# Two transformer layers with attention mixers, squared-ReLU MLPs and RMS normalisation

A Trainium2 kernel in Tile, and a series of changes to it. Each change is traced through the code, then its result is given.

The kernel first records every operation through `Sched.op`, which derives dependencies from the boxes each operand reads and writes, and then a list scheduler in `run` orders the operations for the five engines. SBUF tensors made by `sb` are placed in 35 blocks of 1024 words plus one of 512, and PSUM tensors in eight banks, under per-stream quotas set by `limit` and a reserve that holds back tensors of the next phase. The printed matrix products split each fp32 operand into a high part `H` and a remainder `L` and sum three products in PSUM. Activations for the matmuls stay resident in `XH` and `XL`, `norm_x` refills them between sublayers, and `mlp` accumulates its down products into eight `[128, 1024]` tiles. `attn1` computes attention per head pair with a maximum-subtracted softmax, and `final` normalises the second MLP, adds the residual and stores the output.

## The inputs

The reference program's inputs, by name, type and shape:

~~~text
x: float32 [1, 1024, 1024]
p: float32 [1, 1, 1024, 256]
positions: int32 [1, 1024]
attn_norm: float32 [1, 1024]
w_in: float32 [1, 1024, 1968]
gla_gate_w2: float32 [1, 16, 256]
gla_gate_b: float32 [1, 256]
gla_out_norm: float32 [1, 128]
mla_q_norm: float32 [1, 256]
mla_w_uq: float32 [1, 256, 768]
mla_kv_norm: float32 [1, 128]
mla_w_ukv: float32 [1, 128, 1024]
qk_norm_q: float32 [1, 96]
qk_norm_k: float32 [1, 96]
w_out: float32 [1, 1024, 1024]
mlp_norm: float32 [1, 1024]
w_mlp_up: float32 [1, 1024, 4096]
w_mlp_down: float32 [1, 4096, 1024]
ple_norm: float32 [1, 1024]
w_ple_gate: float32 [1, 1024, 1024]
b_ple_gate: float32 [1, 1024]
w_ple_proj: float32 [1, 256, 1024]
g_mix_pre_2: float32 [1, 1024]
w_in_2: float32 [1, 1024, 3328]
b_in_2: float32 [1, 3328]
w_pool_2: float32 [1, 4, 128, 128]
pool_scale_2: float32 [1, 512]
attn_sinks_2: float32 [1, 8]
w_branch_pool_2: float32 [1, 512, 1024]
w_branch_attn_2: float32 [1, 512, 1024]
w_out_2: float32 [1, 1024, 1024]
g_mix_post_2: float32 [1, 1024]
g_mlp_pre_2: float32 [1, 1024]
w_up_2: float32 [1, 1024, 4096]
w_down_2: float32 [1, 4096, 1024]
g_mlp_post_2: float32 [1, 1024]
~~~

## The kernel

This version passes the check below. Parts that the changes do not touch are left out, as marked.

~~~python
import heapq
from contextlib import ExitStack
import numpy as np
import concourse.bass as bass
import concourse.tile as tile
from concourse import mybir
F32 = mybir.dt.float32
F32R = mybir.dt.float32r
BF16 = mybir.dt.bfloat16
I32 = mybir.dt.int32
U8 = mybir.dt.uint8
AF = mybir.ActivationFunctionType
ALU = mybir.AluOpType
AX = mybir.AxisListType
BLOCK = 1024
NBLOCK = 35
EXTRA = 512
KEEP = 256
BANKS = 8
BYTES = {F32: 4, F32R: 4, BF16: 2, I32: 4, U8: 1}
TABLE = {
    AF.Exp: "natural_log_exp_and_others",
# ... lines 23 to 26 left out
class View:
    __slots__ = ("t", "steps", "box", "_ap")
    def __init__(self, t, steps=(), box=None):
        self.t = t
        self.steps = steps
        self.box = box if box is not None else tuple((0, n) for n in t.shape)
        self._ap = None
# ... lines 34 to 49 left out
    def re(self, pat, **kw):
        return View(self.t, self.steps + (("re", pat, kw),), self.box)
    def cast(self, dt):
        return View(self.t, self.steps + (("cast", dt),), self.box)
    def bc(self, shape):
        return View(self.t, self.steps + (("bc", shape),), self.box)
    def pb(self, shape):
        return View(self.t, self.steps + (("pb", shape),), self.box)
    def un(self, axis):
        return View(self.t, self.steps + (("un", axis),), self.box)
    def ap(self, base):
# ... lines 61 to 76 left out
    def shape(self):
        if self._ap is None:
            self._ap = self.ap(self.t.base(None))
        return self._ap.shape
    @property
    def n(self):
        r = 1
        for x in self.shape[1:]:
            r *= x
        return r
    @property
    def psum(self):
        return self.t.kind == "ps"
    def real(self):
        return self.ap(self.t.base(self.t.addr))
class Ten(View):
    __slots__ = ("sch", "kind", "shp", "dt", "name", "stream", "addr", "size", "acc",
                 "left", "first", "keep", "fixed", "end")
    def __init__(self, sch, kind, shape, dt, name, stream, keep=False, fixed=None):
        self.sch = sch
        self.kind = kind
# ... lines 98 to 124 left out
    def shape(self):
        return self.shp
    def base(self, addr):
# ... lines 128 to 133 left out
        if self.kind == "sb":
# ... lines 135 to 138 left out
            else:
                hold, off, _ = addr
                a = hold.tile()[0:self.shp[0], off:off + words]
# ... lines 142 to 153 left out
def overlap(a, b):
    return all(x[0] < y[1] and y[0] < x[1] for x, y in zip(a, b))
def covers(a, b):
    return all(x[0] <= y[0] and y[1] <= x[1] for x, y in zip(a, b))
# ... lines 158 to 161 left out
    def __init__(self, n):
        self.free = [(0, n)]
# ... lines 164 to 198 left out
class Hold:
    def __init__(self, pool, words, dt):
        self.pool = pool
        self.words = words
        self.dt = dt
        self.ap = None
    def tile(self):
        if self.ap is None:
            self.ap = self.pool.tile([128, self.words], self.dt, tag="b", name="b")
        return self.ap
class Blocks:
# ... lines 210 to 248 left out
    def give(self, addr, n):
# ... lines 250 to 252 left out
        if self.used[i] == 0:
            self.clock += 1
            self.when[i] = self.clock
    def room(self, t):
        cls = (t.dt == F32R, t.size <= 64)
        return sum(w - u for (_, w), u, c in zip(self.pools, self.used, self.cls) if u == 0 or c[0] == cls[0])
class Stream:
    def __init__(self, s, name):
        self.s = s
        self.name = name
    def __enter__(self):
        self.old = self.s.stream
        self.s.stream = self.name
    def __exit__(self, *a):
        self.s.stream = self.old
class Clock:
    TICK = 10240 / 3
    NEED = 3120.0
    SPAN = 1700.0
    MARGIN = 500.0
    COLD = 3400.0
    DENSE = (2.2, 1.5)
    HOW = 1
    WANT = 1.0
    def __init__(self):
        self.k = 0
        self.count = 0.0
        self.fast = False
        self.seg = []
# ... lines 282 to 287 left out
    def run(self, t, cost, cols):
        e = self.step(t, cost, cols)
        self.seg.append((t, e, cols))
        return e
# ... lines 292 to 318 left out
class Sched:
    XLAT = 150.0
    SLAT = 127.0
    PATIENCE = 12000.0
    RESERVE = 9000
    WINDOW = 24
# ... lines 325 to 339 left out
    def perm(self, ap, name):
        t = Ten(self, "fix", tuple(ap.shape), ap.dtype, name, self.stream, True, ap)
        return t
    def sb(self, shape, dt=F32, name="t", keep=False):
        t = Ten(self, "sb", shape, dt, name, self.stream, keep)
        self.tens.append(t)
        return t
    def ps(self, shape, name="ps"):
        t = Ten(self, "ps", shape, F32, name, self.stream)
        self.tens.append(t)
        return t
    def fix(self, ap, name):
        t = Ten(self, "dram", tuple(ap.shape), ap.dtype, name, self.stream, True, ap)
        return t
    def on(self, stream):
        return Stream(self, stream)
    def limit(self, **kw):
        q = dict(self._q)
        for k, v in kw.items():
            q[tuple(k.split("_")) if "_" in k else k] = v
        self._q = q
    def op(self, eng, cost, emit, reads, writes, nbytes=0, table=None, cols=0.0):
        reads = list(reads) + self.after
        o = Op()
        o.i = len(self.ops)
        o.eng = eng
        o.cost = cost
        o.emit = emit
        o.bytes = nbytes
        o.stream = self.stream
        o.prio = o.i + self.bias
        o.quota = self._q
        o.table = table
        o.cols = cols
        o.phase = self.phase
        o.outs = []
        o.news = []
        o.label = self.label
        deps = {}
        tens = {}
        for v in reads:
            t = v.t
            tens[id(t)] = t
            if t.kind in ("sb", "ps") and t.first is None:
                raise RuntimeError(f"read of unwritten {t.name}")
            for (p, box, w) in t.acc:
                if w and overlap(box, v.box):
                    deps[p.i] = True
        for v in writes:
            t = v.t
            tens[id(t)] = t
            if t.first is None:
                t.first = o
                if t.kind in ("sb", "ps"):
                    o.news.append(t)
            keepacc = []
            for e in t.acc:
                (p, box, w) = e
                if overlap(box, v.box):
                    deps.setdefault(p.i, w)
                    if covers(v.box, box):
                        continue
                keepacc.append(e)
            t.acc = keepacc
        for v in reads:
            v.t.acc.append((o, v.box, False))
        for v in writes:
            v.t.acc.append((o, v.box, True))
        for t in tens.values():
            if t.first is not None and t.first is not o:
                deps.setdefault(t.first.i, None)
        deps.pop(o.i, None)
        o.deps = deps
        o.tens = list(tens.values())
        for t in o.tens:
            t.left += 1
        self.ops.append(o)
        return o
    def run(self, verbose=False):
# ... lines 419 to 434 left out
        for o in ops:
            for d in o.deps:
                ops[d].outs.append(o)
        engs = ["PE", "ACT", "DVE", "POOL", "SP"]
        free = {e: 0.0 for e in engs}
        heaps = {e: [] for e in engs}
# ... lines 441 to 446 left out
        def avail(o):
            if o.ready <= t:
                heapq.heappush(heaps[o.eng], (o.prio, o.i))
            else:
                heapq.heappush(future[o.eng], (o.ready, o.prio, o.i))
        for o in ops:
            if o.nleft == 0:
                avail(o)
        def can(o):
            if o.phase > minp[0]:
                if o.phase > minp[0] + 1:
                    return False
                for x in o.news:
                    if x.kind == "sb" and sp["sb"].room(x) < o.quota.get("reserve", self.RESERVE) + x.size:
                        return False
                    if x.kind == "ps":
                        f = o.quota.get("floor", 0)
                        if sum(max(0, a + m - max(a, f)) for a, m in sp["ps"].free) < 2 + x.size:
                            return False
            taken = []
            ok = True
            for x in o.news:
                k = (x.stream, x.kind)
                q = o.quota.get(k)
                lst = order[k]
                p = ptr[k]
                pend = 0
                n = 0
                while lst[p] is not x:
                    if lst[p].addr is None and all(lst[p] is not y for y, _ in taken):
                        pend += lst[p].size
                        n += 1
                        if n > self.WINDOW:
                            break
                    p += 1
                if n > self.WINDOW or (q is not None and n and live[k] + pend + x.size > q) or \
                        (q is not None and live[k] + x.size > q):
                    ok = False
# ... lines 485 to 661 left out
class Ops:
    def __init__(self, s):
        self.s = s
        self.nc = s.nc
    @staticmethod
    def _v(*xs):
        return [x for x in xs if isinstance(x, View)]
    @staticmethod
    def _r(x):
        return x.real() if isinstance(x, View) else x
    def mm(self, out, pairs, first=True, last=True, chunk=8):
        r = self._r
        nc = self.nc
        n = len(pairs)
        for c0 in range(0, n, chunk):
            part = pairs[c0:c0 + chunk]
            cost = 0.0
            cols = 0.0
            for l, m, *_ in part:
                w, c = m.n, l.n
                cols += w * l.shape[0] / 128.0 * (4 if m.real_dt() == F32 else 0.35 if c <= 64 and w <= 128 else 1)
                if m.real_dt() == F32R:
                    cost += max(w / 2.4, c / 1.2) + 2
                elif m.real_dt() == F32:
                    cost += 2 * max(w / 1.2, c / 1.2) + 5
                else:
                    cost += max(w, 60) / 2.4 + 3
            def emit(part=part, c0=c0):
                for j, (l, m, *d) in enumerate(part):
                    i = c0 + j
                    got = nc.tensor.matmul(r(d[0] if d else out), r(l), r(m), start=(first and i == 0), stop=(last and i == n - 1))
                return got
            reads = []
            for l, m, *_ in part:
                reads += [l, m]
            if not (first and c0 == 0):
                reads.append(out)
            self.s.op("PE", cost, emit, reads, [out], cols=cols)
    def tr(self, out, in_, ident):
        r = self._r
        self.s.op("PE", max(in_.shape[0], in_.n) / 1.2 + 2, lambda: self.nc.tensor.transpose(r(out), r(in_), r(ident)), [in_, ident], [out],
                  cols=2 * in_.shape[0] * in_.shape[0] / 128.0)
    def act(self, out, in_, func, bias=None, scale=None, accum=None):
        r = self._r
        cost = (55 if in_.psum else 95) + in_.n * 0.832 + (93 if accum is not None else 0) + 90 * bool(self._v(bias, scale))
        def emit():
            kw = {}
            if bias is not None:
                kw["bias"] = r(bias)
            if scale is not None:
                kw["scale"] = r(scale)
            if accum is not None:
                kw["accum_out"] = r(accum)
            return self.nc.scalar.activation(out=r(out), in_=r(in_), func=func, **kw)
        self.s.op("ACT", cost, emit, self._v(in_, bias, scale), self._v(out, accum), table=TABLE.get(func))
    def _dve(self, n, fast):
        return 69 + n * (0.52 if fast else 1.042)
    def tt(self, out, a, b, op, eng="DVE"):
        r = self._r
        if eng == "DVE":
            self.s.op("DVE", self._dve(out.n, False),
                      lambda: self.nc.vector.tensor_tensor(out=r(out), in0=r(a), in1=r(b), op=op), [a, b], [out])
        else:
            self.s.op("POOL", (460 if op == ALU.pow else 147 + 1.67 * out.n if any(st[0] == "bc" for st in b.steps) else 124 + 2.15 * out.n),
                      lambda: self.nc.gpsimd.tensor_tensor(out=r(out), in0=r(a), in1=r(b), op=op), [a, b], [out])
    def ts(self, out, a, s1, op0, s2=None, op1=None, eng="DVE"):
        r = self._r
        e = self.nc.vector if eng == "DVE" else self.nc.gpsimd
        def emit():
            kw = {}
            if op1 is not None:
                kw = dict(scalar2=r(s2), op1=op1)
            else:
                kw = dict(scalar2=None)
            return e.tensor_scalar(out=r(out), in0=r(a), scalar1=r(s1), op0=op0, **kw)
        cost = self._dve(out.n, not a.psum) if eng == "DVE" else 100 + 1.0 * out.n
        if self._v(s1, s2):
            cost = cost + 60 * len(self._v(s1, s2)) if eng == "DVE" else 260 + 3.33 * out.n
        self.s.op(eng, cost, emit, self._v(a, s1, s2), [out])
    def stt(self, out, a, s, b, op0, op1):
        r = self._r
        self.s.op("DVE", self._dve(out.n, False) + 60 * isinstance(s, View),
                  lambda: self.nc.vector.scalar_tensor_tensor(out=r(out), in0=r(a), scalar=r(s), in1=r(b), op0=op0, op1=op1),
                  self._v(a, s, b), [out])
    def cp(self, out, a):
        r = self._r
        self.s.op("DVE", self._dve(out.n, not a.psum),
                  lambda: self.nc.vector.tensor_copy(out=r(out), in_=r(a)), [a], [out])
    def red(self, out, a, op):
        r = self._r
        self.s.op("DVE", self._dve(a.n, False),
                  lambda: self.nc.vector.tensor_reduce(out=r(out), in_=r(a), op=op, axis=AX.X), [a], [out])
    def cpred(self, out, mask, data):
        r = self._r
        self.s.op("DVE", self._dve(out.n, False),
                  lambda: self.nc.vector.copy_predicated(out=r(out), mask=r(mask), data=r(data)), [mask, data, out], [out])
    def recip(self, out, a):
        r = self._r
        self.s.op("DVE", 69 + 6.3 * out.n, lambda: self.nc.vector.reciprocal(out=r(out), in_=r(a)), [a], [out])
    def scan(self, out, a, b, init, op0, op1):
        r = self._r
        self.s.op("DVE", self._dve(out.n, False),
                  lambda: self.nc.vector.tensor_tensor_scan(out=r(out), data0=r(a), data1=r(b), initial=init, op0=op0, op1=op1),
                  [a, b], [out])
    def memset(self, out, val, eng="DVE"):
        r = self._r
        e = self.nc.vector if eng == "DVE" else self.nc.gpsimd
        self.s.op(eng, (69 if out.psum else 8) + 0.52 * out.n, lambda: e.memset(r(out), val), [], [out])
    def dma(self, out, in_):
        r = self._r
        n = 1
        for x in out.shape:
            n *= x
        self.s.op("SP", 60.0, lambda: self.nc.sync.dma_start(out=r(out), in_=r(in_)), [in_], [out], nbytes=n * 4)
def _real_dt(v):
    dt = v.t.dt
    for s in v.steps:
        if s[0] == "cast":
            dt = s[1]
    return dt
View.real_dt = _real_dt
S = 1024
D = 1024
NT = 8
EPS = 1e-6
SPAN = 256
INV2PI = 0.15915494309189535
MAGIC = 12582912.0
PI2_A = 6.28125
PI2_B = 0.00193500518798828125
PI2_C = 3.0199159819564e-07
LEVELS = (64, 32, 16, 8, 4, 2, 1)
def cut(v, j, w=512):
    return v[:, j * w:(j + 1) * w]
RSV = 9000
OUTP = 1
OUTB = 2500
APS = dict(l_sb=3072, w_sb=13312, m_ps=1, f_ps=2, g_ps=3, a_ps=7, raw_sb=3072, kv_sb=9216, reserve=9000)
class Net(Ops):
    def __init__(self, s, ins, cst, out, scratch, perm):
        super().__init__(s)
# ... lines 803 to 806 left out
        self.ident = perm("ident", [128, 128], F32)
        self.dma(self.ident, cst["ident"])
        self.mhalf = perm("mhalf", [128, 1], F32)
        self.memset(self.mhalf, -0.5)
        self.one = perm("one", [128, 1], F32)
        self.memset(self.one, 1.0)
        self.XH = perm("XH", [128, NT, 8, 128], F32R)
        self.XL = perm("XL", [128, NT, 8, 128], F32R)
        self.x = lambda tt, k: (self.XH[:, tt, k, :], self.XL[:, tt, k, :])
    def load(self, name, src, shape, dt=F32, keep=False):
        t = self.s.sb(shape, dt, name, keep)
        self.dma(t, src)
        return t
    def fetch(self, name, src, shape):
        keep = self.s.stream
        self.s.stream = "l"
        t = self.load(name, src, shape)
        self.s.stream = keep
        return t
    def gain(self, name, lo=0, hi=None, keep=False):
        src = self.i[name]
        hi = src.shp[-1] if hi is None else hi
        t = self.s.sb([128, hi - lo], F32, name, keep)
        self.dma(t, src[0:1, lo:hi].pb([128, hi - lo]))
        return t
    def split(self, raw, H, L):
        self.act(H, raw, AF.Copy)
        self.tt(L, raw, H.cast(F32), ALU.subtract)
    def wsplit(self, src, a, b, name="w"):
        keep = self.s.stream
        self.s.stream = "w"
        if not isinstance(src, (list, tuple)):
            src = [(None, src)]
        with self.s.on("raw"):
            raw = self.s.sb([128, a, b], F32, "raw")
        for dst, v in src:
            self.dma(raw if dst is None else raw[dst], v)
        H = self.s.sb([128, a, b], F32R, "wH")
        L = self.s.sb([128, a, b], F32R, "wL")
        self.split(raw, H, L)
        self.s.stream = keep
        return H, L
    @staticmethod
    def p3(lh, ll, mh, ml):
        return [(lh, mh), (lh, ml), (ll, mh)]
    def wcols(self, name, c0, c1, kn=8, k0=0):
        w = self.i[name]
        n = c1 - c0
        return [self.wsplit(w[0, k * 256:(k + 1) * 256, c0:c1].re("(k p) c -> p k c", p=128), 2, n)
                for k in range(k0 // 2, (k0 + kn) // 2)]
    def wstat(self, name, c0, rows=8):
        w = self.i[name]
        return self.wsplit(w[0, :, c0:c0 + 128].re("(k p) c -> p k c", p=128), rows, 128)
    def tmajor(self, ps, tt, W, x):
# ... lines 861 to 864 left out
        self.mm(ps, pr)
    def fmajor(self, ps, hf, H, L, XH, XL, nk=8):
        pr = []
        for k in range(nk):
            pr += self.p3(H[:, k, :], L[:, k, :], XH[:, hf * 4:hf * 4 + 4, k, :], XL[:, hf * 4:hf * 4 + 4, k, :])
        self.mm(ps, pr)
    def newton(self, r, v, n):
        t = self.s.sb([128, n], F32, "nt")
        if n == 1:
            self.ts(t, r, r, ALU.mult, v, ALU.mult)
        else:
            self.tt(t, r, r, ALU.mult)
            self.tt(t, t, v, ALU.mult)
        self.ts(t, t, -0.5, ALU.mult, 1.5, ALU.add)
        r1 = self.s.sb([128, n], F32, "nr")
        self.tt(r1, r, t, ALU.mult)
        return r1
    def rsq(self, v, n, how):
        r = self.s.sb([128, n], F32, "r")
        if how == "pow":
            self.tt(r, v, self.mhalf if n == 1 else self.mhalf.bc([128, n]), ALU.pow, eng="POOL")
        else:
            l = self.s.sb([128, n], F32, "lnv")
            self.act(l, v, AF.Ln)
            self.act(r, l, AF.Exp, scale=-0.5)
        return self.newton(r, v, n)
    def rms(self, x, n, how="pow", width=None):
        sq = self.s.sb([128, n], F32, "sq")
        ss = self.s.sb([128, 1], F32, "ss")
        self.act(sq, x, AF.Square, accum=ss)
        v = self.s.sb([128, 1], F32, "v")
        self.ts(v, ss, 1.0 / n, ALU.mult, EPS, ALU.add)
        return self.rsq(v, 1, how)
    def to_x(self, src, tt, k0, n, XH, XL):
        for q in range(0, n, 4):
            m = min(4, n - q)
            ps = self.s.ps([128, m, 128], "trp")
            for j in range(m):
                self.tr(ps[:, j, :], src[:, (q + j) * 128:(q + j + 1) * 128], self.ident)
            H = XH[:, tt, k0 + q:k0 + q + m, :]
            self.act(H, ps, AF.Copy)
            self.tt(XL[:, tt, k0 + q:k0 + q + m, :], ps, H.cast(F32), ALU.subtract)
    def norm_x(self, ht, tt, g, how="pow"):
        with self.s.on("n"):
            r = self.rms(ht, D, how)
            xn = self.s.sb([128, D], F32, "xn")
            self.stt(xn, ht, r, g, ALU.mult, ALU.mult)
            self.to_x(xn, tt, 0, 8, self.XH, self.XL)
    def tables1(self):
        s = self.s
        pos = s.sb([128, NT], I32, "pos")
        self.dma(pos, self.i["positions"][0, :].re("(t p) -> p t", p=128))
        pf = s.sb([128, NT], F32, "posf")
        self.cp(pf, pos)
        inv = self.load("invf", self.cst["invf"][0:1, :].pb([128, 16]), [128, 16])
        sh = [128, NT, 16]
        ang = s.sb(sh, F32, "ang")
        self.tt(ang, pf.un(2).bc(sh), inv.un(1).bc(sh), ALU.mult)
        n = s.sb(sh, F32, "rn")
        self.ts(n, ang, INV2PI, ALU.mult, MAGIC, ALU.add)
        self.ts(n, n, MAGIC, ALU.subtract)
        fl = lambda v: v.re("p a b -> p (a b)")
        for c in (PI2_A, PI2_B, PI2_C):
            self.stt(fl(ang), fl(n), -c, fl(ang), ALU.mult, ALU.add)
        self.ts(ang, ang, 3.1415925, ALU.min, -3.1415925, ALU.max)
        sn = s.sb(sh, F32, "sin")
        cs = s.sb(sh, F32, "cos")
        self.act(sn, ang, AF.Sin)
        self.act(cs, ang, AF.Abs)
        self.ts(cs, cs, -1.0, ALU.mult, 1.5707963267948966, ALU.add)
        self.act(cs, cs, AF.Sin)
        self.T = {}
        for nm in ("qk_norm_q", "qk_norm_k"):
            g = self.gain(nm, 64, 96)
            a = s.sb([128, NT, 32], F32, "T1")
            b = s.sb([128, NT, 32], F32, "T2")
            for h in range(2):
                gb = g[:, h * 16:(h + 1) * 16].un(1).bc(sh)
                self.tt(a[:, :, h * 16:(h + 1) * 16], cs, gb, ALU.mult)
                self.tt(b[:, :, (1 - h) * 16:(2 - h) * 16], sn, gb, ALU.mult)
            self.ts(b[:, :, 0:16], b[:, :, 0:16], -1.0, ALU.mult)
            gc = s.sb([96, 1], F32, "gc")
            self.memset(gc[64:96], 1.0)
            self.dma(gc[0:64], self.i[nm][0:1, 0:64].re("o d -> d o"))
            self.T[nm] = (a, b, gc)
    def rope(self, x, H, half, T1, T2, lo, tmp):
        w = 2 * half
        a = self.s.sb([128, H, w], F32, tmp + "a")
        b = self.s.sb([128, H, w], F32, tmp + "b")
        xr = x[:, :, lo:lo + w]
        self.tt(a, xr, T1.un(1).bc([128, H, w]), ALU.mult)
        self.tt(b[:, :, 0:half], x[:, :, lo + half:lo + w], T2[:, 0:half].un(1).bc([128, H, half]), ALU.mult)
        self.tt(b[:, :, half:w], x[:, :, lo:lo + half], T2[:, half:w].un(1).bc([128, H, half]), ALU.mult)
        return a, b
    def qkv1(self, tt, pc):
# ... lines 960 to 964 left out
        v = s.sb([128, 2], F32, "v2")
        for j, (lo, hi) in enumerate(((0, 256), (256, 384))):
            sq = s.sb([128, hi - lo], F32, "sq")
            ss = s.sb([128, 1], F32, "ss")
            self.act(sq, c[:, lo:hi], AF.Square, accum=ss)
            self.ts(v[:, j:j + 1], ss, 1.0 / (hi - lo), ALU.mult, EPS, ALU.add)
        skr = s.sb([128, 1], F32, "skr")
        sqr = s.sb([128, 32], F32, "sqr")
# ... lines 973 to 993 left out
        for j in range(2):
            pr = []
            for k in range(2):
                H, L = uq[k]
# ... lines 998 to 1004 left out
        for j in range(2):
            H, L = ukv
# ... lines 1007 to 1019 left out
        self.tt(qn, qn, r16[:, 0:8].un(2).bc([128, 8, 96]), ALU.mult)
        self.dma(self.d_v[:, tt], vn)
        T1, T2, gcq = self.T["qk_norm_q"]
        a, b = self.rope(qn, 8, 16, T1[:, tt, :], T2[:, tt, :], 64, "rq")
        self.tt(qn[:, :, 64:96], a, b, ALU.add)
# ... lines 1025 to 1028 left out
        self.tt(kn[:, :, 64:96], a.bc([128, 8, 32]), r16[:, 8:16].un(2).bc([128, 8, 32]), ALU.mult)
        for src, gc, dst in ((qn, gcq, self.d_q), (kn, gck, self.d_k)):
            o = s.sb([96, 8, 128], F32, "qkT")
            for j in range(2):
                ps = s.ps([96, 4, 128], "trq")
                for h in range(4):
                    self.tr(ps[:, h, :], src[:, j * 4 + h, :], self.ident)
                self.act(o[:, j * 4:j * 4 + 4, :], ps, AF.Copy, scale=gc)
            self.dma(dst[:, :, tt * 128:(tt + 1) * 128], o)
        s.stream = "m"
    def attn1(self, pr):
        s = self.s
        s.label = f"attn{pr}"
        scale = 96.0 ** -0.5
        def part(src, shape, st="kv"):
            with s.on("raw"):
                raw = s.sb(shape, F32, "raw")
            self.dma(raw, src)
            with s.on(st):
                H = s.sb(shape, F32R, "kvH")
                L = s.sb(shape, F32R, "kvL")
            self.split(raw, H, L)
            return H, L
        K = [part(self.d_k[:, 2 * pr + j, :], [96, S]) for j in range(2)]
        vH, vL = part(self.d_v[:, :, 2 * pr:2 * pr + 2, :].re("p t h d -> p t (h d)"), [128, NT, 128])
        s.stream = "a"
        for qp in range(NT // 2):
            QH, QL = part(self.d_q[:, 2 * pr:2 * pr + 2, qp * 256:(qp + 1) * 256], [96, 2, 256], "a")
            units = []
            for j in range(2):
                for u in range(2):
                    units.append((j, u) + self.scores(K[j], QH[:, j, u * 128:(u + 1) * 128], QL[:, j, u * 128:(u + 1) * 128],
                                                      2 * qp + u + 1, scale))
            po = s.ps([64, 2, 256], "po")
            n0, n1 = 2 * qp + 1, 2 * qp + 2
            for j in range(2):
                PH, PL = [], []
                P0, P1 = units[2 * j][2], units[2 * j + 1][2]
                for b0 in range(0, n1, 2):
                    pT = s.ps([128, 2, 2, 128], "pT")
                    PH.append(s.sb([128, 2, 2, 128], F32R, "PH"))
                    PL.append(s.sb([128, 2, 2, 128], F32R, "PL"))
                    for b in (b0, b0 + 1):
                        for u, P in ((0, P0), (1, P1)):
                            if b < 2 * qp + u + 1:
                                self.tr(pT[:, b - b0, u, :], P[:, b, :], self.ident)
                    for lo, hi, u in ((b0, b0 + 2, 0),) if b0 + 1 < n0 else ((b0, b0 + 1, 0), (b0 + 1, b0 + 2, 1)):
                        H = PH[-1][:, lo - b0:hi - b0, u:2, :]
                        src = pT[:, lo - b0:hi - b0, u:2, :]
                        self.act(H, src, AF.Copy)
                        self.tt(PL[-1][:, lo - b0:hi - b0, u:2, :], src, H.cast(F32), ALU.subtract)
                d = slice(j * 64, j * 64 + 64)
                fl = lambda v: v.re("p u t -> p (u t)")
                pv = []
                for b in range(n0):
                    pv += self.p3(vH[:, b, d], vL[:, b, d], fl(PH[b // 2][:, b % 2]), fl(PL[b // 2][:, b % 2]))
                last = self.p3(vH[:, n0, d], vL[:, n0, d], PH[-1][:, 1, 1, :], PL[-1][:, 1, 1, :])
                pv[1:1] = [(l, m, po[:, j, 128:256]) for l, m in last]
                self.mm(po[:, j, :], pv, chunk=len(pv))
            for j in range(2):
                d = slice(j * 64, j * 64 + 64)
                H = self.XH[d, 2 * qp:2 * qp + 2, 4 + pr, :]
                pv = po[:, j, :].re("p (u t) -> p u t", u=2)
                self.act(H, pv, AF.Copy)
                self.tt(self.XL[d, 2 * qp:2 * qp + 2, 4 + pr, :], pv, H.cast(F32), ALU.subtract)
        s.stream = "m"
    def scores(self, K, qH, qL, nk, scale):
        s = self.s
        kH, kL = K
        cuts = [(0, nk)] if nk <= 4 else [(0, (nk + 1) // 2), ((nk + 1) // 2, nk)]
        ng = len(cuts)
        mg = s.sb([128, ng], F32, "mg")
        nm = s.sb([128, ng], F32, "nm")
        sm = s.sb([128, ng], F32, "sums")
        P = s.sb([128, nk, 128], F32, "P")
        for g, (b0, b1) in enumerate(cuts):
            n = b1 - b0
            pS = s.ps([128, n, 128], "pS")
            w = slice(b0 * 128, b1 * 128)
            self.mm(pS.re("p a b -> p (a b)"), self.p3(qH, qL, kH[:, w], kL[:, w]))
            if b1 == nk:
                self.memset(pS[0:64, n - 1, 64:128], -1e30)
            self.red(mg[:, g:g + 1], pS.re("p a b -> p (a b)"), ALU.max)
            self.ts(nm[:, g:g + 1], mg[:, g:g + 1], -scale, ALU.mult)
            self.act(P[:, b0:b1, :], pS, AF.Exp, bias=nm[:, g:g + 1], scale=scale, accum=sm[:, g:g + 1])
        f = s.sb([128, ng], F32, "fac")
        if ng == 1:
            self.recip(f, sm)
        else:
            e = s.sb([128, 2], F32, "e")
            M = s.sb([128, 1], F32, "M")
            self.red(M, nm, ALU.min)
            self.act(e, nm, AF.Exp, bias=M, scale=-1.0)
            self.tt(sm, sm, e, ALU.mult)
            R = s.sb([128, 1], F32, "R")
            self.red(R, sm, ALU.add)
            self.recip(R, R)
            self.ts(f, e, R, ALU.mult)
        for g, (b0, b1) in enumerate(cuts):
            Pg = P[:, b0:b1, :]
            self.tt(Pg, Pg, f[:, g:g + 1].un(2).bc([128, b1 - b0, 128]), ALU.mult, eng="POOL")
        return (P,)
    def gla_prep(self, hf, qk, bT):
        s = self.s
        s.stream = "g"
        s.label = f"glap{hf}"
        res = []
        for p in range(2):
# ... lines 1137 to 1155 left out
            AT = s.sb([128, 8, 128], F32, "AT")
            self.tt(AT, self.ident.un(1).bc([128, 8, 128]), pd.re("p w j -> p (w j)").un(2).bc([128, 8, 128]), ALU.mult)
            for li, B in enumerate(LEVELS):
# ... lines 1159 to 1169 left out
                Z = self.RZ[p][li % 2]
# ... lines 1171 to 1182 left out
            E = s.sb([128, 4, 128], F32, "E")
# ... lines 1184 to 1241 left out
    def gla_gate(self, pg):
        G = self.s.sb([128, 4, 128], F32, "G")
# ... lines 1244 to 1247 left out
        return G
    def gla_out(self, o, ss, G):
        s = self.s
        s.stream = "g2"
# ... lines 1252 to 1257 left out
    def mixer1(self):
        s = self.s
        XH, XL = self.XH, self.XL
# ... lines 1261 to 1271 left out
        def wc(k):
            rows = w[0, k * 256:(k + 1) * 256]
            return self.wsplit([((slice(None), slice(None), slice(0, 416)), rows[:, 1552:1968].re("(k p) c -> p k c", p=128)),
                                ((slice(None), slice(None), slice(416, 432)), rows[:, 1024:1040].re("(k p) c -> p k c", p=128))],
                               2, 432)
        xt[1] = self.fetch("x", x[0, 128:256, :], [128, D])
        WC = [wc(k) for k in range(4)]
# ... lines 1279 to 1287 left out
        for tt in range(NT):
# ... lines 1289 to 1294 left out
            if tt == 0:
                W = self.wcols("w_in", 512, 768)
# ... lines 1297 to 1319 left out
        W = [self.wstat("w_in", m * 128) for m in range(4)]
# ... lines 1321 to 1333 left out
        W = self.wcols("w_in", 768, 1024)
# ... lines 1335 to 1339 left out
        W = self.wcols("w_in", 1040, 1552)
        G = []
# ... lines 1342 to 1362 left out
    def out1a(self):
# ... lines 1364 to 1370 left out
        for c in range(2):
            s.label = f"wouta{c}"
            W = self.wcols("w_out", c * 512, c * 512 + 512, kn=4)
            for tt in range(NT):
# ... lines 1375 to 1377 left out
                self.tmajor(ps, tt, W, self.x)
                self.tt(cut(self.h[tt], c), ps, xr, ALU.add)
    def out1b(self):
        s = self.s
        s.phase += 1
        s.limit(l_sb=3072, w_sb=18432, m_ps=4, floor=0, reserve=9000)
        for c in range(2):
            s.label = f"wout{c}"
            W = self.wcols("w_out", c * 512, c * 512 + 512, kn=4, k0=4)
            if c == 1:
                g = self.gain("mlp_norm")
            for tt in range(NT):
                ps = s.ps([128, 512], "pwo")
                self.tmajor(ps, tt, W, lambda tt, k: self.x(tt, k + 4))
                self.tt(cut(self.h[tt], c), ps, cut(self.h[tt], c), ALU.add)
                if c == 1:
                    self.norm_x(self.h[tt], tt, g)
    def mlp(self, up, down, acc, add):
        s = self.s
        s.phase += 1
        s.limit(l_sb=3072, w_sb=16384, m_ps=6, n_ps=2, floor=0)
        NG = 16
        XH, XL = self.XH, self.XL
        hid = {}
        first = [not add]
        def emit_up(gi):
            s.label = f"up{gi}"
            W = [self.wstat(up, (gi * 2 + j) * 128) for j in range(2)]
            rr = [s.sb([128, S], F32, "relu") for _ in range(2)]
            for hf in range(2):
                for j in range(2):
                    ps = s.ps([128, 512], "pu")
                    self.fmajor(ps, hf, *W[j], XH, XL)
                    self.act(cut(rr[j], hf), ps, AF.Relu)
            for j in range(2):
                self.tt(rr[j], rr[j], rr[j], ALU.mult)
                H = s.sb([128, S], F32R, "hH")
                L = s.sb([128, S], F32R, "hL")
                self.split(rr[j], H, L)
                hid[gi * 2 + j] = (H, L)
        def emit_down(gi):
            s.label = f"down{gi}"
            W = [self.wsplit(self.i[down][0, (gi * 2 + j) * 128:(gi * 2 + j + 1) * 128, :].re("p (a b) -> p a b", a=2), 2, 512)
                 for j in range(2)]
            for tt in range(NT):
                for c in range(2):
                    ps = s.ps([128, 512], "pd")
                    pr = []
                    for j in range(2):
                        H, L = hid[gi * 2 + j]
                        WH, WL = W[j]
                        pr += self.p3(H[:, tt * 128:(tt + 1) * 128], L[:, tt * 128:(tt + 1) * 128], WH[:, c, :], WL[:, c, :])
                    self.mm(ps, pr)
                    hv = cut(acc[tt], c)
                    if gi == 0 and not add:
                        self.act(hv, ps, AF.Copy)
                    else:
                        self.tt(hv, ps, hv, ALU.add)
        emit_up(0)
        for gi in range(NG):
            if gi + 1 < NG:
                emit_up(gi + 1)
            emit_down(gi)
    def ple(self):
        s = self.s
        XH, XL = self.XH, self.XL
        s.phase += 1
        s.label = "ple"
        g = self.gain("ple_norm")
        s.stream = "p"
        s.limit(p_ps=1, m_ps=5, n_ps=2, w_sb=14336)
        PH = [s.sb([128, 4, 2, 128], F32R, "PH") for _ in range(2)]
        PL = [s.sb([128, 4, 2, 128], F32R, "PL") for _ in range(2)]
        for tt in range(NT):
            pt = self.fetch("p", self.i["p"][0, 0, tt * 128:(tt + 1) * 128, :], [128, 256])
            self.to_x(pt, tt % 4, 0, 2, PH[tt // 4], PL[tt // 4])
        s.stream = "m"
        for tt in range(NT):
            self.norm_x(self.h[tt], tt, g)
        self.d_x = [self.scratch(f"dx{t}", [128, D]) for t in range(NT)]
        for c in range(2):
            s.label = f"ple{c}"
            W = self.wcols("w_ple_gate", c * 512, c * 512 + 512)
            Wp = self.wcols("w_ple_proj", c * 512, c * 512 + 512, kn=2)
            b = self.gain("b_ple_gate", c * 512, c * 512 + 512)
            if c == 1:
                g2 = self.gain("g_mix_pre_2")
            for tt in range(NT):
                ps = s.ps([128, 512], "pg")
                self.tmajor(ps, tt, W, self.x)
                pp = s.ps([128, 512], "pp")
                self.tmajor(pp, tt, Wp, lambda tt, k: (PH[tt // 4][:, tt % 4, k, :], PL[tt // 4][:, tt % 4, k, :]))
                gt = s.sb([128, 512], F32, "gate")
                self.tt(gt, ps, b, ALU.add)
                self.act(gt, gt, AF.Sigmoid)
                self.tt(gt, pp, gt, ALU.mult)
                hv = cut(self.h[tt], c)
                self.tt(hv, hv, gt, ALU.add)
                if c == 1:
                    self.dma(self.d_x[tt], self.h[tt])
                    self.norm_x(self.h[tt], tt, g2)
    def attn2(self, tt, pq, pkv):
# ... lines 1480 to 1506 left out
        for g in range(2):
# ... lines 1508 to 1515 left out
            S_ = s.sb([128, 4, w], F32, "S2")
# ... lines 1517 to 1521 left out
            P = s.sb([128, 4, w], F32, "P2")
# ... lines 1523 to 1525 left out
            for j in range(2):
                PT = s.sb([128, 2, nb, 128], F32, "PT2")
# ... lines 1528 to 1548 left out
    def mixer2(self):
        s = self.s
        XH, XL = self.XH, self.XL
# ... lines 1552 to 1557 left out
        YH = [s.sb([128, S], F32R, "YH") for _ in range(4)]
        YL = [s.sb([128, S], F32R, "YL") for _ in range(4)]
# ... lines 1560 to 1581 left out
        for gi in range(4):
            s.label = f"pool{gi}"
            s.stream = "m"
            W = self.wstat("w_in_2", gi * 128)
# ... lines 1586 to 1603 left out
            DH = s.sb([128, 1, S], F32R, "DH")
            DL = s.sb([128, 1, S], F32R, "DL")
            self.split(prev.un(1), DH, DL)
            s.stream = "m"
            WH, WL = self.wsplit(self.i["w_pool_2"][0, gi].un(1), 1, 128)
            s.stream = "g"
            for hf in range(2):
                ps = s.ps([128, 512], "pm2")
                self.mm(ps, self.p3(WH[:, 0, :], WL[:, 0, :], DH[:, 0, hf * 512:(hf + 1) * 512], DL[:, 0, hf * 512:(hf + 1) * 512]))
                H = cut(YH[gi], hf)
# ... lines 1614 to 1617 left out
        for c in range(4):
            s.label = f"gates{c}"
            W = self.wcols("w_in_2", 1280 + c * 512, 1792 + c * 512)
# ... lines 1621 to 1651 left out
        s.phase += 1
        s.limit(l_sb=3072, w_sb=18432, m_ps=4)
        for c in range(2):
            s.label = f"wout2_{c}"
            W = self.wcols("w_out_2", c * 512, c * 512 + 512)
# ... lines 1657 to 1659 left out
            for tt in range(NT):
# ... lines 1661 to 1663 left out
                self.tmajor(ps, tt, W, self.x)
                self.act(cut(mix[tt], c), ps, AF.Copy)
                if c == 1:
                    xr = self.fetch("xr2", self.d_x[tt], [128, D])
                    self.post(mix[tt], xr, gp)
                    self.dma(self.d_x1[tt], xr)
                    self.norm_x(xr, tt, gm)
    def post(self, y, x, g):
        r = self.rms(y, D)
        self.stt(y, y, r, g, ALU.mult, ALU.mult)
        self.tt(x, x, y, ALU.add)
    def final(self, ff):
        s = self.s
        s.label = "final"
        g = self.gain("g_mlp_post_2")
        for tt in range(NT):
            xr = self.fetch("xf", self.d_x1[tt], [128, D])
            self.post(ff[tt], xr, g)
            self.dma(self.out[0, tt * 128:(tt + 1) * 128, :], xr)
    def program(self):
        s = self.s
        self.mixer1()
        self.out1b()
        self.mlp("w_mlp_up", "w_mlp_down", self.h, True)
        self.ple()
        self.mixer2()
        s.stream = "h"
        ff = [s.sb([128, D], F32, f"ff{t}") for t in range(NT)]
        s.stream = "m"
        self.mlp("w_up_2", "w_down_2", ff, False)
        self.final(ff)
def constants():
    c = {}
# ... lines 1697 to 1726 left out
def build(tc, ins, cst, out, run=None):
    nc = tc.nc
    ctx = ExitStack()
    keep = ctx.enter_context(tc.tile_pool(name="keep", bufs=1))
    words = [BLOCK] * NBLOCK + [EXTRA]
    pools = [(ctx.enter_context(tc.tile_pool(name=f"b{i}", bufs=1)), w) for i, w in enumerate(words)]
    pp = ctx.enter_context(tc.tile_pool(name="banks", bufs=1, space=bass.MemoryType.PSUM))
    banks = pp.tile([128, BANKS * 512], F32, name="banks")
    dp = ctx.enter_context(tc.tile_pool(name="scratch", bufs=1, space=bass.MemoryType.DRAM))
    def perm(name, shape, dt):
        return s.perm(keep.tile(shape, dt, name=name), name)
    dummy = [dp.tile([128, BLOCK], dt, name=f"shape{i}") for i, dt in enumerate((F32, F32R))]
    s = Sched(nc, pools, dummy[0], dummy[1], banks)
    def scratch(name, shape):
        return s.fix(dp.tile(shape, F32, name=name), name)
# ... lines 1742 to 1751 left out
_INS = ['x', 'p', 'positions', 'attn_norm', 'w_in', 'gla_gate_w2', 'gla_gate_b', 'gla_out_norm', 'mla_q_norm',
# ... lines 1753 to 1756 left out
def kernel(**inputs):
# ... lines 1758 to 1761 left out
    for name in _INS:
        a = np.ascontiguousarray(inputs[name])
        arrays[f"in_{name}_dram"] = a
        ins[name] = nc.dram_tensor(f"in_{name}_dram", a.shape, mybir.dt.from_np(a.dtype), kind="ExternalInput").ap()
    for name, a in constants().items():
        arrays[f"c_{name}_dram"] = a
        cst[name] = nc.dram_tensor(f"c_{name}_dram", a.shape, mybir.dt.from_np(a.dtype), kind="ExternalInput").ap()
    out = nc.dram_tensor("out_0_dram", (1, S, D), F32, kind="ExternalOutput").ap()
# ... lines 1770 to 1774 left out
~~~

## The check

Each version is built for the chip and then run in the instruction-level simulator with its race detector on. The run must end, and the outputs must be finite and agree with the reference within bounds. A version can fail by a data race (a PSUM bank conflict among them), a semaphore race, a deadlock, NaN or inf, wrong values, a read of memory that it has not written, or a refusal by the build. The simulator fills memory that was never written with NaN and refuses most reads of bytes that still belong to an earlier tile. Tile gives a tile its slot at its first write; tiles of one tag take their slots in the order in which the code first writes them, while other ready work may be reordered; a deadlock over slots is found when the kernel is built.

## Change 1, to the kernel above

~~~diff
--- before.py
+++ after.py
@@ -793,6 +793,7 @@
 LEVELS = (64, 32, 16, 8, 4, 2, 1)
 def cut(v, j, w=512):
     return v[:, j * w:(j + 1) * w]
+MLPG = [(2 * i, 2 * i + 1) for i in range(14)] + [(28, 29, 30, 31)]
 RSV = 9000
 OUTP = 1
 OUTB = 2500
@@ -888,12 +889,17 @@
             self.act(l, v, AF.Ln)
             self.act(r, l, AF.Exp, scale=-0.5)
         return self.newton(r, v, n)
-    def rms(self, x, n, how="pow", width=None):
-        sq = self.s.sb([128, n], F32, "sq")
-        ss = self.s.sb([128, 1], F32, "ss")
-        self.act(sq, x, AF.Square, accum=ss)
+    def rms(self, x, n, how="pow", halves=1):
+        w = n // halves
+        ss = self.s.sb([128, halves], F32, "ss")
+        for i in range(halves):
+            sq = self.s.sb([128, w], F32, "sq")
+            self.act(sq, x[:, i * w:(i + 1) * w], AF.Square, scale=n ** -0.5, accum=ss[:, i:i + 1])
         v = self.s.sb([128, 1], F32, "v")
-        self.ts(v, ss, 1.0 / n, ALU.mult, EPS, ALU.add)
+        if halves == 1:
+            self.ts(v, ss, EPS, ALU.add)
+        else:
+            self.ts(v, ss[:, 0:1], ss[:, 1:2], ALU.add, EPS, ALU.add)
         return self.rsq(v, 1, how)
     def to_x(self, src, tt, k0, n, XH, XL):
         for q in range(0, n, 4):
@@ -1396,36 +1402,37 @@
         s = self.s
         s.phase += 1
         s.limit(l_sb=3072, w_sb=16384, m_ps=6, n_ps=2, floor=0)
-        NG = 16
         XH, XL = self.XH, self.XL
         hid = {}
-        first = [not add]
+        groups = MLPG
         def emit_up(gi):
             s.label = f"up{gi}"
-            W = [self.wstat(up, (gi * 2 + j) * 128) for j in range(2)]
-            rr = [s.sb([128, S], F32, "relu") for _ in range(2)]
-            for hf in range(2):
-                for j in range(2):
-                    ps = s.ps([128, 512], "pu")
-                    self.fmajor(ps, hf, *W[j], XH, XL)
-                    self.act(cut(rr[j], hf), ps, AF.Relu)
-            for j in range(2):
-                self.tt(rr[j], rr[j], rr[j], ALU.mult)
-                H = s.sb([128, S], F32R, "hH")
-                L = s.sb([128, S], F32R, "hL")
-                self.split(rr[j], H, L)
-                hid[gi * 2 + j] = (H, L)
+            fs = groups[gi]
+            for f0 in range(0, len(fs), 2):
+                pair = fs[f0:f0 + 2]
+                W = [self.wstat(up, f * 128) for f in pair]
+                rr = [s.sb([128, S], F32, "relu") for _ in pair]
+                for hf in range(2):
+                    for j in range(len(pair)):
+                        ps = s.ps([128, 512], "pu")
+                        self.fmajor(ps, hf, *W[j], XH, XL)
+                        self.act(cut(rr[j], hf), ps, AF.Relu)
+                for j, f in enumerate(pair):
+                    self.tt(rr[j], rr[j], rr[j], ALU.mult)
+                    H = s.sb([128, S], F32R, "hH")
+                    L = s.sb([128, S], F32R, "hL")
+                    self.split(rr[j], H, L)
+                    hid[f] = (H, L)
         def emit_down(gi):
             s.label = f"down{gi}"
-            W = [self.wsplit(self.i[down][0, (gi * 2 + j) * 128:(gi * 2 + j + 1) * 128, :].re("p (a b) -> p a b", a=2), 2, 512)
-                 for j in range(2)]
+            fs = groups[gi]
+            W = [self.wsplit(self.i[down][0, f * 128:(f + 1) * 128, :].re("p (a b) -> p a b", a=2), 2, 512) for f in fs]
             for tt in range(NT):
                 for c in range(2):
                     ps = s.ps([128, 512], "pd")
                     pr = []
-                    for j in range(2):
-                        H, L = hid[gi * 2 + j]
-                        WH, WL = W[j]
+                    for f, (WH, WL) in zip(fs, W):
+                        H, L = hid[f]
                         pr += self.p3(H[:, tt * 128:(tt + 1) * 128], L[:, tt * 128:(tt + 1) * 128], WH[:, c, :], WL[:, c, :])
                     self.mm(ps, pr)
                     hv = cut(acc[tt], c)
@@ -1434,8 +1441,8 @@
                     else:
                         self.tt(hv, ps, hv, ALU.add)
         emit_up(0)
-        for gi in range(NG):
-            if gi + 1 < NG:
+        for gi in range(len(groups)):
+            if gi + 1 < len(groups):
                 emit_up(gi + 1)
             emit_down(gi)
     def ple(self):
@@ -1668,10 +1675,14 @@
                     self.post(mix[tt], xr, gp)
                     self.dma(self.d_x1[tt], xr)
                     self.norm_x(xr, tt, gm)
-    def post(self, y, x, g):
-        r = self.rms(y, D)
-        self.stt(y, y, r, g, ALU.mult, ALU.mult)
-        self.tt(x, x, y, ALU.add)
+    def post(self, y, x, g, out=None):
+        r = self.rms(y, D, halves=2)
+        for c in range(2):
+            yc, xc = cut(y, c), cut(x, c)
+            self.tt(yc, yc, cut(g, c), ALU.mult, eng="POOL" if out is None else "DVE")
+            self.stt(xc, yc, r, xc, ALU.mult, ALU.add)
+            if out is not None:
+                self.dma(cut(out, c), xc)
     def final(self, ff):
         s = self.s
         s.label = "final"
~~~

The MLP now works through the groups in `MLPG`, the last holding four feature blocks, `rms` moves 1/n into the Square's scale, and `post` works in halves. Two things are to be checked: whether the four-block group's weights and `hid` tensors can all find space under `w_sb` and the block pools, and whether `v` still holds the mean square plus `EPS` for every caller of `rms`.

Each down weight is a `wH` and a `wL` of 1024 words, so group (28, 29, 30, 31) needs 8192 words, half of `w_sb=16384`. `can` adds `pend` for earlier unplaced tensors of a stream, so a later weight cannot take that share. The group's `hid` tensors need eight blocks, `acc` eight, its weights eight and one pair's `relu` two: 26 of 35. Until the second pair's four `hid` are written, its four up-weight blocks stand in their place, and group 13's eight blocks bring the count to 34. Group 13's down pass reads nothing of group 14 and gives back its four `hid` and four weight blocks. No weights of the same MLP follow. Space suffices, and 14 * 2 + 4 covers all 32 features once through `zip(fs, W)`.

`rms` passes `scale=n ** -0.5` to the Square, which is 1/32 for D = 1024. The Trainium skill ("ScalarE: Activation LUTs") gives func(scale * in + bias), so `ss` accumulates x²/1024. One half then takes `self.ts(v, ss, EPS, ALU.add)`. Two halves each sum 512 columns with the same n, and `v` is `ss[:, 0:1]` plus `ss[:, 1:2]` plus `EPS`. Both printed calls, in `norm_x` and `post`, get the mean square plus `EPS`.

Verdict: it passes the check.

Result: the version passed the check.

## Change 2, on top of change 1

~~~diff
--- before.py
+++ after.py
@@ -1431,8 +1431,9 @@
                 for c in range(2):
                     ps = s.ps([128, 512], "pd")
                     pr = []
-                    for f, (WH, WL) in zip(fs, W):
-                        H, L = hid[f]
+                    for j in range(2):
+                        H, L = hid[gi * 2 + j]
+                        WH, WL = W[j]
                         pr += self.p3(H[:, tt * 128:(tt + 1) * 128], L[:, tt * 128:(tt + 1) * 128], WH[:, c, :], WL[:, c, :])
                     self.mm(ps, pr)
                     hv = cut(acc[tt], c)
@@ -1689,8 +1690,7 @@
         g = self.gain("g_mlp_post_2")
         for tt in range(NT):
             xr = self.fetch("xf", self.d_x1[tt], [128, D])
-            self.post(ff[tt], xr, g)
-            self.dma(self.out[0, tt * 128:(tt + 1) * 128, :], xr)
+            self.post(ff[tt], xr, g, self.out[0, tt * 128:(tt + 1) * 128, :])
     def program(self):
         s = self.s
         self.mixer1()
~~~

`emit_down` now picks its operands by `hid[gi * 2 + j]` and `W[j]` for two values of `j`, and `final` lets `post` store the output in halves. Two things are to be checked: whether every feature block in `groups[gi]` is added to `acc` exactly once, and whether each half of `out` is stored only after its `stt` has written it.

`MLPG` makes group 14 the features (28, 29, 30, 31). `emit_up(14)` fills `hid[28]` to `hid[31]`, and `W` in `emit_down(14)` has four entries. The inner loop is now `for j in range(2)`. For `gi` from 0 to 13 the keys `gi * 2 + j` match `groups[gi]`. For `gi` = 14 they are 28 and 29, with `W[0]` and `W[1]`.

Features 30 and 31 therefore never enter `pr`, which holds 6 pairs in place of 12. `mm` still starts at `i == 0` and stops at `n - 1`, so the bank closes cleanly on a short sum. Both calls of `mlp` use `MLPG`, so `self.h` and `ff` each lack two of 32 feature blocks.

In `post`, `self.stt(xc, yc, r, xc, ALU.mult, ALU.add)` writes `xc`, and `self.dma(cut(out, c), xc)` lists `xc` as a read. The boxes overlap, so the store depends on that write, and the two halves cover columns 0 to 1023 once. The stores are ordered, but they carry finite values computed from the incomplete sums to `self.out`.

Verdict: it gives wrong values.

Result: the version gave wrong values.

~~~text
output 0 (1, 1024, 1024): relative error 1.207e-01 (under 2e-2 is asked for); farthest at (0, 26, 129): -9.197748184204102 for -6.0633625984191895
~~~

## Change 3, on top of change 1

This one passes the check and is taken as given; some later changes start from it.

~~~diff
--- before.py
+++ after.py
@@ -457,7 +457,7 @@
                 if o.phase > minp[0] + 1:
                     return False
                 for x in o.news:
-                    if x.kind == "sb" and sp["sb"].room(x) < o.quota.get("reserve", self.RESERVE) + x.size:
+                    if x.kind == "sb" and sp["sb"].room(x) < o.quota.get(("reserve", o.stream), o.quota.get("reserve", self.RESERVE)) + x.size:
                         return False
                     if x.kind == "ps":
                         f = o.quota.get("floor", 0)
@@ -793,7 +793,9 @@
 LEVELS = (64, 32, 16, 8, 4, 2, 1)
 def cut(v, j, w=512):
     return v[:, j * w:(j + 1) * w]
-MLPG = [(2 * i, 2 * i + 1) for i in range(14)] + [(28, 29, 30, 31)]
+RN = 2048
+PAIRS = [(2 * i, 2 * i + 1) for i in range(16)]
+MLPG = (PAIRS[:14] + [(28, 29, 30, 31)], PAIRS)
 RSV = 9000
 OUTP = 1
 OUTB = 2500
@@ -889,11 +891,11 @@
             self.act(l, v, AF.Ln)
             self.act(r, l, AF.Exp, scale=-0.5)
         return self.newton(r, v, n)
-    def rms(self, x, n, how="pow", halves=1):
+    def rms(self, x, n, how="pow", halves=1, junk=None):
         w = n // halves
         ss = self.s.sb([128, halves], F32, "ss")
         for i in range(halves):
-            sq = self.s.sb([128, w], F32, "sq")
+            sq = self.s.sb([128, w], F32, "sq") if junk is None else junk
             self.act(sq, x[:, i * w:(i + 1) * w], AF.Square, scale=n ** -0.5, accum=ss[:, i:i + 1])
         v = self.s.sb([128, 1], F32, "v")
         if halves == 1:
@@ -1404,7 +1406,7 @@
         s.limit(l_sb=3072, w_sb=16384, m_ps=6, n_ps=2, floor=0)
         XH, XL = self.XH, self.XL
         hid = {}
-        groups = MLPG
+        groups = MLPG[add]
         def emit_up(gi):
             s.label = f"up{gi}"
             fs = groups[gi]
@@ -1452,7 +1454,7 @@
         s.label = "ple"
         g = self.gain("ple_norm")
         s.stream = "p"
-        s.limit(p_ps=1, m_ps=5, n_ps=2, w_sb=14336)
+        s.limit(p_ps=1, m_ps=5, n_ps=2, w_sb=14336, reserve_n=RN, reserve_p=RN)
         PH = [s.sb([128, 4, 2, 128], F32R, "PH") for _ in range(2)]
         PL = [s.sb([128, 4, 2, 128], F32R, "PL") for _ in range(2)]
         for tt in range(NT):
@@ -1689,8 +1691,7 @@
         g = self.gain("g_mlp_post_2")
         for tt in range(NT):
             xr = self.fetch("xf", self.d_x1[tt], [128, D])
-            self.post(ff[tt], xr, g)
-            self.dma(self.out[0, tt * 128:(tt + 1) * 128, :], xr)
+            self.post(ff[tt], xr, g, self.out[0, tt * 128:(tt + 1) * 128, :])
     def program(self):
         s = self.s
         self.mixer1()
~~~

## Change 4, on top of change 3

~~~diff
--- before.py
+++ after.py
@@ -794,6 +794,7 @@
 def cut(v, j, w=512):
     return v[:, j * w:(j + 1) * w]
 RN = 2048
+NB = -300
 PAIRS = [(2 * i, 2 * i + 1) for i in range(16)]
 MLPG = (PAIRS[:14] + [(28, 29, 30, 31)], PAIRS)
 RSV = 9000
@@ -912,12 +913,14 @@
             H = XH[:, tt, k0 + q:k0 + q + m, :]
             self.act(H, ps, AF.Copy)
             self.tt(XL[:, tt, k0 + q:k0 + q + m, :], ps, H.cast(F32), ALU.subtract)
-    def norm_x(self, ht, tt, g, how="pow"):
+    def norm_x(self, ht, tt, g, how="pow", bias=None):
+        self.s.bias = NB if bias is None else bias
         with self.s.on("n"):
-            r = self.rms(ht, D, how)
             xn = self.s.sb([128, D], F32, "xn")
+            r = self.rms(ht, D, how, junk=xn)
             self.stt(xn, ht, r, g, ALU.mult, ALU.mult)
             self.to_x(xn, tt, 0, 8, self.XH, self.XL)
+        self.s.bias = 0
     def tables1(self):
         s = self.s
         pos = s.sb([128, NT], I32, "pos")
~~~

`norm_x` now gives its operations a priority bias of `NB` and uses `xn` as the Square's discarded output. Two things are to be checked: whether operations moved ahead by `NB` can take blocks and banks without starving earlier operations that must finish first, and whether `xn` is overwritten by `stt` after the Square and before `to_x` reads it.

In the printed lines the bias enters only `o.prio = o.i + self.bias`; `deps` still use `o.i`, so no operand is read earlier than its writer allows. Each `norm_x` takes one 1024-word `xn`, where `sq` and `xn` were two before. Its Square reads `ht`. In the loops of `out1b`, `ple` and the second output projection, that value already depends on the matmuls that read `XH[:, tt]`. Once `xn` is placed, the rest of the chain waits for a gain, for the small tensors of `rms`, for its own operations and for banks, and then returns the block. The `trp` banks are capped by `n_ps=2`, beside `m_ps=6` in `mlp` and `m_ps=5` with `p_ps=1` in `ple`, eight in each case. The earlier operations keep their own banks and get the block back.

The Square writes `xn` through `junk=xn` and is its `first`. `self.stt(xn, ht, r, g, ALU.mult, ALU.mult)` writes the same box, which gives a dependency on the Square, and `r` descends from `ss` as well. The `stt` box covers the Square's entry in `acc`, so each `tr` in `to_x` depends on `stt` and reads the normalised tile.

Verdict: it passes the check.

Result: the version passed the check.

## Change 5, to the kernel above

~~~diff
--- before.py
+++ after.py
@@ -888,12 +888,17 @@
             self.act(l, v, AF.Ln)
             self.act(r, l, AF.Exp, scale=-0.5)
         return self.newton(r, v, n)
-    def rms(self, x, n, how="pow", width=None):
-        sq = self.s.sb([128, n], F32, "sq")
-        ss = self.s.sb([128, 1], F32, "ss")
-        self.act(sq, x, AF.Square, accum=ss)
+    def rms(self, x, n, how="pow", halves=1, junk=None):
+        w = n // halves
+        ss = self.s.sb([128, halves], F32, "ss")
+        for i in range(halves):
+            sq = self.s.sb([128, w], F32, "sq") if junk is None else junk
+            self.act(sq, x[:, i * w:(i + 1) * w], AF.Square, scale=n ** -0.5, accum=ss[:, i:i + 1])
         v = self.s.sb([128, 1], F32, "v")
-        self.ts(v, ss, 1.0 / n, ALU.mult, EPS, ALU.add)
+        if halves == 1:
+            self.ts(v, ss, EPS, ALU.add)
+        else:
+            self.ts(v, ss[:, 0:1], ss[:, 1:2], ALU.add, EPS, ALU.add)
         return self.rsq(v, 1, how)
     def to_x(self, src, tt, k0, n, XH, XL):
         for q in range(0, n, 4):
~~~

`rms` gains `halves` and `junk` parameters in place of `width`, and moves the division by n into the Square's scale. Two things are to be checked: whether every existing caller passes an `x` for which `x[:, i * w:(i + 1) * w]` is the whole input and does not need `width`, and whether `ss` plus `EPS` equals the former value of `v`.

The printed callers are `self.rms(ht, D, how)` in `norm_x` and `self.rms(y, D)` in `post`. Neither passes a fourth argument, and the old body never read `width`. With `halves` 1, `w` is `n // 1` = 1024 and the loop runs once, so the slice is `x[:, 0:1024]`. `h[tt]` is copied by `self.dma(self.d_x[tt], self.h[tt])` to a `[128, D]` scratch, and `ff` is allocated `[128, D]`, so that slice is the full row. `junk` stays None, so `sq` is still a separate tensor that nothing reads. These callers receive the whole input.

`v` was `ss` times 1/1024 plus `EPS`. Now the Square has `scale=n ** -0.5`, which is 1/32. The Trainium skill ("ScalarE: Activation LUTs") gives out = func(scale * in + bias), so each term is (x/32)² = x²/1024 and `accum` sums them. `self.ts(v, ss, EPS, ALU.add)` then adds `EPS` alone, with `scalar2=None`. A factor of 1/32 is a power of two, so it only shifts exponents. `v` is the same quantity, and `rsq` receives it unchanged.

Verdict: it passes the check.

Result: the version passed the check.

## Change 6, on top of change 3

~~~diff
--- before.py
+++ after.py
@@ -457,7 +457,7 @@
                 if o.phase > minp[0] + 1:
                     return False
                 for x in o.news:
-                    if x.kind == "sb" and sp["sb"].room(x) < o.quota.get(("reserve", o.stream), o.quota.get("reserve", self.RESERVE)) + x.size:
+                    if x.kind == "sb" and sp["sb"].room(x) < o.quota.get("reserve", self.RESERVE) + x.size:
                         return False
                     if x.kind == "ps":
                         f = o.quota.get("floor", 0)
@@ -747,10 +747,10 @@
         r = self._r
         self.s.op("DVE", self._dve(out.n, not a.psum),
                   lambda: self.nc.vector.tensor_copy(out=r(out), in_=r(a)), [a], [out])
-    def red(self, out, a, op):
+    def red(self, out, a, op, neg=None):
         r = self._r
         self.s.op("DVE", self._dve(a.n, False),
-                  lambda: self.nc.vector.tensor_reduce(out=r(out), in_=r(a), op=op, axis=AX.X), [a], [out])
+                  lambda: self.nc.vector.tensor_reduce(out=r(out), in_=r(a), op=op, axis=AX.X, negate=neg), [a], [out])
     def cpred(self, out, mask, data):
         r = self._r
         self.s.op("DVE", self._dve(out.n, False),
@@ -794,6 +794,7 @@
 def cut(v, j, w=512):
     return v[:, j * w:(j + 1) * w]
 RN = 2048
+NB = -100
 PAIRS = [(2 * i, 2 * i + 1) for i in range(16)]
 MLPG = (PAIRS[:14] + [(28, 29, 30, 31)], PAIRS)
 RSV = 9000
@@ -912,12 +913,14 @@
             H = XH[:, tt, k0 + q:k0 + q + m, :]
             self.act(H, ps, AF.Copy)
             self.tt(XL[:, tt, k0 + q:k0 + q + m, :], ps, H.cast(F32), ALU.subtract)
-    def norm_x(self, ht, tt, g, how="pow"):
+    def norm_x(self, ht, tt, g, how="pow", bias=None):
+        self.s.bias = NB if bias is None else bias
         with self.s.on("n"):
-            r = self.rms(ht, D, how)
             xn = self.s.sb([128, D], F32, "xn")
+            r = self.rms(ht, D, how, junk=xn)
             self.stt(xn, ht, r, g, ALU.mult, ALU.mult)
             self.to_x(xn, tt, 0, 8, self.XH, self.XL)
+        self.s.bias = 0
     def tables1(self):
         s = self.s
         pos = s.sb([128, NT], I32, "pos")
@@ -954,6 +957,8 @@
             gc = s.sb([96, 1], F32, "gc")
             self.memset(gc[64:96], 1.0)
             self.dma(gc[0:64], self.i[nm][0:1, 0:64].re("o d -> d o"))
+            if nm == "qk_norm_q":
+                self.ts(gc, gc, 96.0 ** -0.5, ALU.mult)
             self.T[nm] = (a, b, gc)
     def rope(self, x, H, half, T1, T2, lo, tmp):
         w = 2 * half
@@ -1047,7 +1052,6 @@
     def attn1(self, pr):
         s = self.s
         s.label = f"attn{pr}"
-        scale = 96.0 ** -0.5
         def part(src, shape, st="kv"):
             with s.on("raw"):
                 raw = s.sb(shape, F32, "raw")
@@ -1066,7 +1070,7 @@
             for j in range(2):
                 for u in range(2):
                     units.append((j, u) + self.scores(K[j], QH[:, j, u * 128:(u + 1) * 128], QL[:, j, u * 128:(u + 1) * 128],
-                                                      2 * qp + u + 1, scale))
+                                                      2 * qp + u + 1))
             po = s.ps([64, 2, 256], "po")
             n0, n1 = 2 * qp + 1, 2 * qp + 2
             for j in range(2):
@@ -1100,12 +1104,11 @@
                 self.act(H, pv, AF.Copy)
                 self.tt(self.XL[d, 2 * qp:2 * qp + 2, 4 + pr, :], pv, H.cast(F32), ALU.subtract)
         s.stream = "m"
-    def scores(self, K, qH, qL, nk, scale):
+    def scores(self, K, qH, qL, nk):
         s = self.s
         kH, kL = K
         cuts = [(0, nk)] if nk <= 4 else [(0, (nk + 1) // 2), ((nk + 1) // 2, nk)]
         ng = len(cuts)
-        mg = s.sb([128, ng], F32, "mg")
         nm = s.sb([128, ng], F32, "nm")
         sm = s.sb([128, ng], F32, "sums")
         P = s.sb([128, nk, 128], F32, "P")
@@ -1116,9 +1119,8 @@
             self.mm(pS.re("p a b -> p (a b)"), self.p3(qH, qL, kH[:, w], kL[:, w]))
             if b1 == nk:
                 self.memset(pS[0:64, n - 1, 64:128], -1e30)
-            self.red(mg[:, g:g + 1], pS.re("p a b -> p (a b)"), ALU.max)
-            self.ts(nm[:, g:g + 1], mg[:, g:g + 1], -scale, ALU.mult)
-            self.act(P[:, b0:b1, :], pS, AF.Exp, bias=nm[:, g:g + 1], scale=scale, accum=sm[:, g:g + 1])
+            self.red(nm[:, g:g + 1], pS.re("p a b -> p (a b)"), ALU.max, neg=True)
+            self.act(P[:, b0:b1, :], pS, AF.Exp, bias=nm[:, g:g + 1], accum=sm[:, g:g + 1])
         f = s.sb([128, ng], F32, "fac")
         if ng == 1:
             self.recip(f, sm)
~~~

The attention scale moves into the query `gc`, a negating `red` replaces `mg`, `norm_x` gains `NB` and uses `xn` as junk, and `can` uses one reserve again. Two things are to be checked: whether scaled `gc` and `red`, with `neg` set or unset, give `scores` the same `nm`, `M` and `P`, and whether `norm_x`'s reprioritized operations always find space without blocking earlier ones.

`gc` is filled by a memset of rows 64 to 95 and a DMA of rows 0 to 63. `self.ts(gc, gc, 96.0 ** -0.5, ALU.mult)` overlaps both boxes and follows both. Only `qk_norm_q` gets it, and `qkv1` applies it as `scale=gc` to all 96 query rows. `pS` thus arrives multiplied by the former `scale`. `red` with `neg=True` gives `nm` = -max(pS), which equals the former -scale * max, and Exp of `pS` + `nm` is the former `P`. The -1e30 entries still vanish. `M` and `R` pass `negate=None`, which asks for no negation, so the minimum and the sum stand.

`norm_x` places one 1024-word `xn` per tile. A next-phase tensor must again leave the full `reserve`, which `out1b` sets to 9000 words. In the loops of `out1b`, `ple` and the second output projection, the Square's input depends on the matmuls that read `XH[:, tt]`, so the chain drains and returns its block. `n_ps=2` beside `m_ps=6`, or `m_ps=5` and `p_ps=1`, totals eight banks. In the printed lines `NB` alters `o.prio` and not `deps`. Earlier operations get the block back, and `stt` overwrites `xn` after the Square.

Verdict: it passes the check.

Result: the version passed the check.
